# A change to a kernel

A Trainium2 kernel in raw Bass. Each change is traced through the code before it is run; then its result is given, and at the end why.

## The inputs

From the reference program:

~~~python
D_MODEL = 1024
BATCH = 1
SEQ = 256
DEPTH = 1
CHUNK = 64
ATTN_HEADS = 8
ATTN_KV_HEADS = 2
HEAD_DIM = 64
ATTN_WIDTH = ATTN_HEADS * HEAD_DIM
KV_WIDTH = ATTN_KV_HEADS * HEAD_DIM
ATTN_SCALE = HEAD_DIM ** -0.5
IDX_HEADS = 4
IDX_DIM = 64
IDX_ROPE_DIM = 32
IDX_SCALE = (IDX_HEADS ** -0.5) * (IDX_DIM ** -0.5)
IDX_TOPK_MAX = 256
QUERY_BLOCK = 128
POOL_GROUPS = 4
POOL_WINDOWS = (2, 4, 8, 16)
POOL_WIDTH = 512
POOL_GROUP_DIM = POOL_WIDTH // POOL_GROUPS
N_EXPERTS = 32
TOP_K = 4
EXPERT_DIM = D_MODEL
SWIGLU_ALPHA = 1.702
SWIGLU_LIMIT = 7.0
EXPERT_BLOCK = 256
ROPE_THETA = 10000.0
NORM_EPS = 1e-6
IN_SPLITS = (ATTN_WIDTH, KV_WIDTH, KV_WIDTH, IDX_HEADS * IDX_DIM, IDX_DIM, IDX_HEADS, POOL_WIDTH, D_MODEL, D_MODEL)
IN_WIDTH = ATTN_WIDTH + 2 * KV_WIDTH + IDX_HEADS * IDX_DIM + IDX_DIM + IDX_HEADS + POOL_WIDTH + 2 * D_MODEL
kernel_name = "hybrid_dsa_pool_moe_block"
_drawn_inputs = setup_inputs
def setup_inputs(seed: int = 0) -> dict:
    key = jax.random.key(seed)
    ks = jax.random.split(key, 24)
    L = DEPTH
    def normal(k, shape, scale):
        return jax.random.normal(k, shape, jnp.float32) * scale
    x = normal(ks[0], (BATCH, SEQ, D_MODEL), 1.0)
    offsets = jax.random.randint(ks[1], (BATCH, 1), 0, 16, dtype=jnp.int32) * CHUNK
    positions = jnp.arange(SEQ, dtype=jnp.int32)[None, :] + offsets
    return {
        "x": x,
        "positions": positions,
        "norm1_g": 1.0 + normal(ks[2], (L, D_MODEL), 0.05),
        "w_in": normal(ks[3], (L, D_MODEL, IN_WIDTH), D_MODEL ** -0.5),
        "q_norm_g": 1.0 + normal(ks[4], (L, HEAD_DIM), 0.05),
        "k_norm_g": 1.0 + normal(ks[5], (L, HEAD_DIM), 0.05),
        "idx_k_norm_g": 1.0 + normal(ks[6], (L, IDX_DIM), 0.05),
        "idx_k_norm_b": normal(ks[7], (L, IDX_DIM), 0.05),
        "w_branch_attn": normal(ks[8], (L, ATTN_WIDTH, D_MODEL), ATTN_WIDTH ** -0.5),
        "pool_mix_w": normal(ks[9], (L, POOL_GROUPS, POOL_GROUP_DIM, POOL_GROUP_DIM), POOL_GROUP_DIM ** -0.5),
        "pool_scale": 1.0 + normal(ks[10], (L, POOL_WIDTH), 0.05),
        "w_branch_pool": normal(ks[11], (L, POOL_WIDTH, D_MODEL), POOL_WIDTH ** -0.5),
        "w_out": normal(ks[12], (L, D_MODEL, D_MODEL), D_MODEL ** -0.5),
        "norm2_g": 1.0 + normal(ks[13], (L, D_MODEL), 0.05),
        "router_w": normal(ks[14], (L, D_MODEL, N_EXPERTS), D_MODEL ** -0.5),
        "router_b": normal(ks[15], (L, N_EXPERTS), 0.01),
        "w_gate_up": normal(ks[16], (L, N_EXPERTS, D_MODEL, 2 * EXPERT_DIM), D_MODEL ** -0.5),
        "b_gate_up": normal(ks[17], (L, N_EXPERTS, 2 * EXPERT_DIM), 0.02),
        "w_down": normal(ks[18], (L, N_EXPERTS, EXPERT_DIM, D_MODEL), EXPERT_DIM ** -0.5),
        "b_down": normal(ks[19], (L, N_EXPERTS, D_MODEL), 0.02),
    }
def setup_inputs(seed=0):
    import zlib
    import numpy as np
    out = dict(_drawn_inputs(seed))
    spreads = {}
    factors = {'q_norm_g': 2.762, 'b_gate_up': 5.549, 'b_down': 6.459}
    for name, (base, spread) in spreads.items():
        noise = np.random.default_rng([zlib.crc32(name.encode()), seed]).standard_normal(out[name].shape)
        drawn = base * np.exp(spread * noise) if base else spread * noise
        out[name] = __import__('jax').numpy.asarray(drawn.astype(out[name].dtype))
    for name, factor in factors.items():
        out[name] = (out[name] * factor).astype(out[name].dtype)
    return out
~~~

## The kernel

This version passes the check below. Parts that the changes do not touch are left out, as marked.

~~~python
import concourse.bass as bass
from concourse import mybir
from contextlib import ExitStack
P = 128
SEQ = 256
D = 1024
NB = SEQ // P
KC = D // P
HEADS, KV, HD = 8, 2, 64
IH, ID, IROPE = 4, 64, 32
CHUNK = 64
N_SEL = 64
GROUPS, PW = 4, 512
# ... lines 14 to 17 left out
BANK = 512
# ... lines 19 to 32 left out
HALVES = 12
PRE_UNITS = 24
EARLY = 5
UW = 4096
HW = 2048
# ... lines 38 to 49 left out
def block_kernel(nc, x_d, pos_d, w_in, w_a, w_b, w_out, mix_d, router_d, w_gu, w_dn, b_dn,
# ... lines 51 to 56 left out
    with ctx:
        def sb(name, width, dt=f32, parts=P):
            return ctx.enter_context(nc.sbuf_tensor(name, [parts, width], dt))
        def sem(name):
            return ctx.enter_context(nc.semaphore(name))
        def v3(ap, a):
            return ap.rearrange("p (a n) -> p a n", a=a)
# ... lines 64 to 70 left out
        half = [slot[s // 2][:, HW * (s % 2):HW * (s % 2) + HW] for s in range(HALVES)]
# ... lines 72 to 76 left out
        rel, pooledT_t = slot[9][:, 0:1024], slot[9][:, 1024:2048]
        bands_t, work_t = slot[9][:, 2048:3584], slot[9][:, 3584:4096]
        scr = sb("scr", 6144)
# ... lines 80 to 111 left out
        siga, sigp = v3(siga_t[:, :], NB), v3(sigp_t[:, :], NB)
# ... lines 113 to 119 left out
        attnT = v3(attnT_t, 4)
        s1, s2, s3, s4 = (v3(t, 4) for t in (pooledT_t[:, 0:512], pooledT_t[:, 512:1024], attnT_t[:, 0:512], attnT_t[:, 512:1024]))
        a11, a12, a21, a22 = hT[:, 0:4, 0:P], hT[:, 4:8, 0:P], hT[:, 0:4, P:2 * P], hT[:, 4:8, P:2 * P]
        gate_w = [[half[8], half[10], half[9], half[11]], [half[0], half[2], half[1], half[3]]]
        gate_t = [[xn_t[:, :], ptb[:, 0:HW]], [half[4], half[5]]]
        wo = [v3(slot[5][:, :], 4), v3(slot[2][:, :], 4)]
        out_w = [wo[0][:, :, 0:512], wo[0][:, :, 512:1024], wo[1][:, :, 0:512], wo[1][:, :, 512:1024]]
        out_t1, out_s1, out_u = v3(xn_t[:, :], 4), v3(sigp_t[:, 0:512], 4), sigp_t[:, 512:1024]
        stack, lgT = invf, sigp_t[:, 0:P]
# ... lines 129 to 134 stand in the diff
        mixw = v3(mixw_t[:, :], GROUPS)
        relu = v3(rel, 4)
        att = [v3(rel, HEADS), v3(xn_t[:, :], HEADS)]
# ... lines 138 to 140 left out
        mixedT, pooledT = v3(kqT_t, GROUPS), v3(pooledT_t, GROUPS)
# ... lines 142 to 154 left out
        bank = [ctx.enter_context(nc.psum_tensor(f"bank{j}", [P, BANK], f32)) for j in range(8)]
        PAIR = [(0, 1), (2, 3), (4, 5), (0, 1), (4, 5), (0, 1), (2, 3), (4, 5)]
        GATE_BANKS = [[bank[j] for j in (2, 3, 4, 5)], [bank[j] for j in (0, 1, 2, 3)]]
        TB = [bank[6], bank[7]]
        SUM = [[bank[4], bank[0]], [bank[5], bank[1]]]
        GB, DB, TU, XY, SB = bank[0:2], bank[2], [bank[3], bank[6]], bank[4:6], bank[7]
        unit_in = [sem(f"unit_in{s}") for s in range(HALVES)]
        unit_used = [sem(f"unit_used{s}") for s in range(HALVES)]
        sums_ready, part_ready = sem("sums_ready"), [sem("part_ready0"), sem("part_ready1")]
# ... lines 164 to 170 stand in the diff
        dn_in = [sem(f"dn_in{j}") for j in range(DN_SLOTS)]
        dn_used = [sem(f"dn_used{j}") for j in range(DN_SLOTS)]
        bgu_in, g2_in, turned_ready, turned_read = sem("bgu_in"), sem("g2_in"), sem("turned_ready"), sem("turned_read")
# ... lines 174 to 177 left out
        dve_step = sem("dve_step")
# ... lines 179 to 181 left out
        job_ready, job_read = sem("job_ready"), sem("job_read")
# ... lines 183 to 227 left out
        (TJ_X, TJ_K, TJ_QI, TJ_KI, TJ_L0, TJ_L1, TJ_Q, TJ_MIX, TJ_POOL, TJ_S0, TJ_S1,
         TJ_P0, TJ_P1, TJ_O, TJ_M, TJ_H2, TJ_R, TJ_RANK) = (
            0, 4, 5, 6, 7, 9, 11, 19, 21, 13, 15, 23, 25, 29, 31, ((35, 36), (40, 38)), (37, 41), (39, 42))
        BJ_WB = 4
        X2 = ((1, 2), (4, 3))
        def short_read(eng, n):
            eng.wait_ge(t_read[0], (n + 1) // 2)
            eng.wait_ge(t_read[1], n // 2)
# ... lines 236 to 243 stand in the diff
            def unit_free(u):
                if u < 8 and u % 2 == 1:
                    sp.wait_ge(job_ready, u + 1)
                elif u < 8:
# ... lines 248 to 264 stand in the diff
                sp.dma_start(v3(half[s][:, 0:w], k), src).then_inc(unit_in[s], 16)
            def load_gu(i, e):
                sp.dma_start(gu_slot[i][:, :], gu_src(e, i % 4)).then_inc(gu_in[i], 16)
            def load_dn(j, e):
                sp.dma_start(dn_slot[j][:, :], dn_src(e, j)).then_inc(dn_in[j], 16)
            def units_used(u):
                for i in range(2):
                    unit_free(u + i)
            src, w = pre_unit_src(0)
            first = v3(half[0][:, 0:w], 4)
            for h in range(2):
# ... lines 276 to 282 stand in the diff
            sp.sem_inc(gu_in[3], 16)
            for s in range(2):
                units_used(12 + 2 * s)
                load_gu(s, 0)
# ... lines 287 to 297 stand in the diff
            sp.dma_start(early[0], gu_src(0, 3)[:, 0:HW]).then_inc(early_in[0], 16)
            for j in range(DN_SLOTS):
                sp.wait_ge(prod_done, OUT_PROD + 6 + j)
# ... lines 301 to 376 left out
            for k in range(1, 16):
                sp.wait_ge(row_in[k - 1], 48 if k <= HALVES else 32)
            sp.wait_ge(out_done, 64)
        @block.gpsimd
        def _(pool_e):
            pool_e.wait_ge(unit_in[0], 16)
# ... lines 383 to 385 left out
            pool_e.wait_ge(unit_in[2], 16)
# ... lines 387 to 400 left out
        def _(act):
# ... lines 402 to 418 left out
            def job(j, dst):
                for b in range(NB):
                    act.wait_ge(job_ready, 2 * j + b + 1)
                    n = groups[j][1]
                    src = bank[PAIR[j][b]][:, 0:n]
                    nc.scalar.activation(dst[:, b, :], src, ACT.Copy, scale=small[:, 128 + b:129 + b]).then_inc(job_read, 1)
            def copy_p1(g, gate):
                act.wait_ge(prod_done, N_PROD * g + 1)
                nc.scalar.activation(gate[:, 0, 0:512], GATE_BANKS[g][0][:, :], ACT.Copy).then_inc(p1_copied, 1)
            def gate_rest(g, gate, b, half, count):
                act.wait_ge(prod_read, N_SUM * g + count)
                t = gate[:, b, 512 * half:512 * half + 512]
                nc.scalar.activation(t, t, ACT.Sigmoid, scale=small[:, 128 + b:129 + b]).then_inc(gate_done, 1)
            def tcopy(j, dst, n=BANK, func=ACT.Copy):
                act.wait_ge(t_ready, j + 1)
                src = TB[j % 2][:, 0:n]
                if len(dst.shape) == 3:
                    src = v3(src, dst.shape[1])
                if len(dst.shape) == 4:
                    src = v4(src, dst.shape[1], dst.shape[2])
                nc.scalar.activation(dst, src, func).then_inc(t_read[j % 2], 1)
# ... lines 440 to 447 left out
            tcopy(TJ_QI, qiT.rearrange("p k (b t) -> p b k t", b=NB))
            tcopy(TJ_KI, kiT_t[:, :], SEQ)
            for par in range(2):
                tcopy(TJ_L0 + par, relu[:, par::2, 0:P], 2 * P, ACT.Relu)
            act.wait_ge(relu_used, 1)
            for par in range(2):
                tcopy(TJ_L1 + par, relu[:, par::2, :], BANK, ACT.Relu)
            for b in range(NB):
                tcopy(TJ_Q + b, qT[:, :, b * P:b * P + P])
            copy_p1(1, sigp)
            for b in range(NB):
# ... lines 459 to 463 left out
                if b == 0:
                    for j in range(2):
                        tcopy(TJ_MIX + j, mixedT[:, 2 * j:2 * j + 2, :])
            gate_rest(0, siga, 0, 0, 4)
            gate_rest(0, siga, 0, 1, 5)
            tcopy(TJ_P0, PT[0][:, 0, 0:4, :])
            gate_rest(0, siga, 1, 1, 6)
            gate_rest(0, siga, 1, 0, 7)
            gate_rest(1, sigp, 0, 0, 4)
# ... lines 473 to 489 stand in the diff
            for b in range(NB):
                act.wait_ge(x2_ready, 2 * b + 2)
                nc.scalar.activation(xn[:, b, :], x[:, b, :], ACT.Square, accum_out=small[:, 128 + b:129 + b]).then_inc(xn_ready, 1)
# ... lines 493 to 495 left out
                nc.scalar.activation(xn[:, b, :].rearrange("p (h k f) -> p h k f", h=2, k=4),
                                     x[:, b, :].rearrange("p (h f k) -> p h k f", h=2, k=4),
                                     ACT.Copy, scale=small[:, 128 + b:129 + b]).then_inc(xn_ready, 1)
# ... lines 499 to 502 left out
            def copy_gu(e, through, acted):
                act.wait_ge(gu_done[e], through)
                act.wait_ge(act_ready, acted)
                nc.scalar.activation(gu_sb[:, 0:512], GB[0][:, :], ACT.Copy).then_inc(gu_copied[0], 1)
# ... lines 507 to 509 left out
            def copy_d(e, count):
                act.wait_ge(d_done, count)
                nc.scalar.activation(dsb[:, 512 * e:512 * e + 512], DB[:, :], ACT.Copy).then_inc(d_copied, 1)
            def pair(q, q1, q2, q3, last):
                act.wait_ge(done["S"], q)
                nc.scalar.activation(selgT, SB[:, :], ACT.Copy).then_inc(read["S"], 1)
# ... lines 516 to 530 left out
            nc.scalar.activation(gatesT, SB[:, 0:SEQ], ACT.Copy).then_inc(gatesT_read, 1)
# ... lines 532 to 536 left out
            nc.scalar.activation(dsb[:, 512:1024], SB[:, :], ACT.Copy).then_inc(last_copied, 1)
            for b in range(NB):
                act.wait_ge(sum_done, 2 * b + 1)
                nc.scalar.activation(x[:, b, 0:512], SUM[b][0][:, :], ACT.Copy).then_inc(out_ready[0], 1)
# ... lines 541 to 543 left out
        def _(dve):
            steps = [0]
            def step(ins):
                steps[0] += 1
                ins.then_inc(dve_step, 1)
                dve.wait_ge(dve_step, steps[0])
            V = nc.vector
            def root_and_reciprocal(col, n, scale, which):
                V.tensor_scalar(small[:, col:col + n], small[:, col:col + n], scale, EPS, ALU.mult, ALU.add).then_inc(ms_ready, 1)
# ... lines 553 to 555 left out
            def gained(j, c0, b, gain):
                dve.wait_ge(t_ready, j + 1)
                g = cols[:, gain + c0:gain + c0 + 4].unsqueeze(2).to_broadcast([P, 4, P])
                V.tensor_tensor(hT[:, c0:c0 + 4, b * P:b * P + P], v3(TB[j % 2][:, :], 4), g, ALU.mult).then_inc(t_read[j % 2], 1)
# ... lines 560 to 578 left out
            V.tensor_scalar(angs[3], angs[4], -1.0, TWO_PI / 4, ALU.mult, ALU.add).then_inc(trig_arg, 1)
# ... lines 580 to 609 left out
            dve.wait_ge(job_read, 2)
            head_squares(k4, KV, 132)
            V.tensor_tensor(s1, a21, a22, ALU.add).then_inc(sums_ready, 1)
            V.tensor_tensor(s3, a11, a21, ALU.subtract).then_inc(sums_ready, 1)
            dve.wait_ge(sums_ready, 2)
            V.tensor_tensor(s2, s1, a11, ALU.subtract).then_inc(sums_ready, 1)
            dve.wait_ge(sums_ready, 3)
            V.tensor_tensor(s4, a12, s2, ALU.subtract).then_inc(sums_ready, 1)
            def part(g, i):
                w11, w12, w21, w22 = gate_w[g]
                t1, t2 = gate_t[g]
# ... lines 621 to 623 left out
                if i == 0:
                    dve.wait_ge(unit_in[base], landed)
                    dve.wait_ge(unit_in[base + 2], landed)
                    if g == 1:
                        dve.wait_ge(job_ready, 6)
                elif i == 1:
                    dve.wait_ge(unit_in[base + 3], landed)
                elif i == 3:
                    dve.wait_ge(unit_in[base + 1], landed)
                    dve.wait_ge(prod_done, N_PROD * g + 1)
                if i > 0:
                    dve.wait_ge(part_ready[g], i)
                V.tensor_tensor(out, a, b, ALU.subtract).then_inc(part_ready[g], 1)
            dve.wait_ge(job_read, 4)
# ... lines 638 to 660 left out
            dve.wait_ge(job_read, 6)
# ... lines 662 to 671 left out
            def gate_sum(g, *which):
                b0, b1, b2, b3 = (t[:, :] for t in GATE_BANKS[g])
                gate = (siga, sigp)[g]
                c11, c12, c21, c22 = gate[:, 0, 0:512], gate[:, 0, 512:1024], gate[:, 1, 0:512], gate[:, 1, 512:1024]
                for i in which:
                    product, out, a, b = [(2, c21, b1, c11), (3, c22, b2, c21), (4, c21, b3, c21), (5, c11, b0, c11),
                                          (6, c12, b1, c22), (6, c22, b3, c22), (7, c21, b2, c21)][i]
                    dve.wait_ge(prod_done, N_PROD * g + product)
                    if i == 0:
                        dve.wait_ge(p1_copied, g + 1)
                    else:
                        dve.wait_ge(prod_read, N_SUM * g + i)
                    V.tensor_tensor(out, a, b, ALU.add).then_inc(prod_read, 1)
            for b in range(NB):
                nk = P * (b + 1)
# ... lines 687 to 704 left out
                step(V.tensor_scalar(pen[:, b, 0:nk], work[:, b, 0:nk], -3.395e38, -1.0e30, ALU.is_gt, ALU.mult))
                if b == 0:
                    gate_sum(0, 0, 1)
            for b in range(NB):
                nk = P * (b + 1)
                per = BANK // nk
# ... lines 711 to 713 left out
                for j in range(HEADS // per):
                    dve.wait_ge(t_ready, first + j + 1)
                    h0 = 4 * (j // 2) + j % 2 if b == 1 else j
                    V.scalar_tensor_tensor(out=att[b][:, h0:h0 + 2 * per - 1:2, :], in0=v3(TB[(first + j) % 2][:, :], per),
                                           scalar=SCALE, in1=pen[:, b, 0:nk].unsqueeze(1).to_broadcast([P, per, nk]),
                                           op0=ALU.mult, op1=ALU.add).then_inc(t_read[(first + j) % 2], 1)
# ... lines 720 to 724 left out
                V.tensor_scalar(mx, mx, -1.0, None, ALU.mult).then_inc(att_masked, 1)
                if b == 0:
                    gate_sum(0, 3, 4)
            def take_pooled(j):
                dve.wait_ge(t_ready, TJ_POOL + j + 1)
# ... lines 730 to 735 stand in the diff
                dve.wait_ge(att_exp, 8 * (b + 1))
                step(V.reciprocal(sums, sums))
# ... lines 738 to 761 stand in the diff
                    step(ins)
            ins.then_inc(stack_ready, 1)
            def out_part(i):
                w11, w12, w21, w22 = out_w
                out, a, b = [(out_t1, w12, w11), (w12, w22, w12), (w11, w22, out_t1), (w21, w21, w11)][i]
                if i == 0:
                    dve.wait_ge(t_ready, TJ_P1 + 4)
                    dve.wait_ge(unit_in[half_of(20)], 32)
                    dve.wait_ge(unit_in[half_of(21)], 32)
                else:
                    dve.wait_ge(out_part_ready, i)
                if i == 1:
                    dve.wait_ge(unit_in[half_of(22)], 32)
                    dve.wait_ge(unit_in[half_of(23)], 32)
# ... lines 776 to 827 stand in the diff
            tcopy(TJ_M + 1, hT[:, 4:8, 0:P])
            out_part(2)
            tcopy(TJ_M + 3, hT[:, 4:8, P:2 * P])
            tops = small[:, 204:220]
            iota4 = iota.unsqueeze(1).unsqueeze(1).to_broadcast([P, NB, 2, T])
            def out_sum(i):
                out, a, b, op = [(out_s1, a21, a22, ALU.add), (a21, a11, a21, ALU.subtract), (a11, out_s1, a11, ALU.subtract),
                                 (a12, a12, a11, ALU.subtract)][i]
# ... lines 836 to 839 left out
                if i >= 2:
                    dve.wait_ge(prod_done, OUT_PROD + i - 1)
                V.tensor_tensor(out, a, b, op).then_inc(out_sums_ready, 1)
            def out_add(*which):
                x11, x12, x21, x22 = x[:, 0, 0:512], x[:, 0, 512:1024], x[:, 1, 0:512], x[:, 1, 512:1024]
                u4 = sigp_t[:, 0:512]
                p2, p6, p5, p3, p7, p4 = (bank[k][:, :] for k in (1, 3, 2, 4, 5, 0))
                for i in which:
                    product, out, a, b = [(1, x11, out_u, x11), (2, x11, p2, x11), (4, out_u, p6, out_u), (4, u4, p5, out_u),
                                          (4, x12, u4, x12), (4, x22, u4, x22), (4, x21, out_u, x21), (5, x12, p3, x12),
                                          (6, x22, p7, x22), (6, x21, p7, x21), (7, x21, p4, x21)][i]
                    dve.wait_ge(prod_done, OUT_PROD + product)
# ... lines 852 to 855 left out
                    V.tensor_tensor(out, a, b, ALU.add).then_inc(out_added, 1)
# ... lines 857 to 859 left out
            def choose(b):
# ... lines 861 to 866 left out
                V.scalar_tensor_tensor(out=lgp[:, b, 0:E], in0=TB[j % 2][:, P:P + E], scalar=small[:, 128 + b:129 + b],
                                       in1=rows[:, R_RB:R_RB + E], op0=ALU.mult, op1=ALU.add).then_inc(t_read[j % 2], 1)
# ... lines 869 to 873 left out
                V.tensor_scalar(small[:, 190 + b:191 + b], tops[:, 8 * b:8 * b + 1], -1.0, None, ALU.mult).then_inc(lg_ready, 1)
# ... lines 875 to 894 left out
            V.tensor_scalar(first_off, TB[j % 2][:, P:P + E], BIG_RANK, None, ALU.add).then_inc(t_read[j % 2], 1)
# ... lines 896 to 906 left out
            V.tensor_tensor(rank[:, 1, :], TB[j % 2][:, 0:E], notm[:, 1, :], ALU.add).then_inc(t_read[j % 2], 1)
# ... lines 908 to 913 left out
            V.tensor_tensor(first_cnt, TU[0][:, 0:E], first_cnt, ALU.add).then_inc(count_read, 1)
# ... lines 915 to 921 left out
            V.tensor_scalar(n_t[:, 0:1], small[:, 223:224], float(PAIRS), float(PAIRS), ALU.mult, ALU.add).then_inc(n_ready, 1)
            dve.wait_ge(n_ready, 1)
            def make_gates():
# ... lines 925 to 928 left out
                V.tensor_tensor(gat, gex, small[:, 220:222].unsqueeze(2).to_broadcast([P, NB, E]), ALU.mult).then_inc(gates_ready, 1)
                dve.wait_ge(gates_ready, 1)
            def take_xgT(count):
                for h in range(2):
                    dve.wait_ge(done[f"X{h}"], count)
                    g = g2_t[:, 4 * h:4 * h + 4].unsqueeze(2).to_broadcast([P, 4, P])
                    V.tensor_tensor(xgT[:, 4 * h:4 * h + 4, :], v3(XY[h][:, :], 4), g, ALU.mult).then_inc(read[f"X{h}"], 1)
            def scale_gates(p, sels, made, made2, turned):
# ... lines 937 to 939 left out
                for b in range(NB):
                    g = gat[:, b, bass.ds(2 * p, 2)].unsqueeze(2).unsqueeze(2).to_broadcast([P, 2, 2, T])
                    V.tensor_tensor(selg[b], sel[:, b, :, :].unsqueeze(2).to_broadcast([P, 2, 2, T]),
                                    g, ALU.mult).then_inc(selg_ready, 1)
                rk = rank[:, :, bass.ds(2 * p, 2)]
                V.tensor_scalar(rk, rk, float(T), None, ALU.subtract).then_inc(rank_down, 1)
# ... lines 946 to 951 left out
            def swiglu(e, expert, cnt, cnt1):
                for h in range(2):
                    dve.wait_ge(done[f"T{h}"], cnt)
                    bias = bgu[:, bass.ds(expert, 1), 4 * h:4 * h + 4, :].rearrange("p e c g -> p (e c) g")
                    V.tensor_tensor(gu1[:, 4 * h:4 * h + 4, :, :], v4(TU[h][:, :], 4, 2),
                                    bias.unsqueeze(3).to_broadcast([P, 4, 2, T]), ALU.add).then_inc(read[f"T{h}"], 1)
# ... lines 958 to 963 left out
                V.scalar_tensor_tensor(out=up1, in0=up1, scalar=1.0, in1=gu1[:, :, 0, :],
                                       op0=ALU.add, op1=ALU.mult).then_inc(prod_ready, 1)
                dve.wait_ge(prod_ready, cnt)
                dve.wait_ge(sig_ready, cnt)
                V.tensor_tensor(actT[e], up1, sg, ALU.mult).then_inc(act_ready, 1)
                dve.wait_ge(act_ready, cnt1)
            def add_to_x(count):
                for j in range(4):
                    b, h = j // 2, j % 2
                    dve.wait_ge(done[f"Y{j}"], count)
                    V.tensor_tensor(x[:, b, 512 * h:512 * h + 512], XY[h][:, :], x[:, b, 512 * h:512 * h + 512],
                                    ALU.add).then_inc(read[f"Y{j}"], 1)
# ... lines 976 to 1005 left out
            for b in range(NB):
                dve.wait_ge(sum_done, 2 * b + 2)
                V.tensor_tensor(x[:, b, 512:1024], SUM[b][1][:, :], x[:, b, 512:1024], ALU.add).then_inc(out_ready[1], 1)
        @block.tensor
        def _(pe):
            MM = nc.tensor.matmul
# ... lines 1012 to 1024 left out
            def transposes(j, srcs):
                dst = t_job(j)
                for k, s in enumerate(srcs):
                    ins = nc.tensor.transpose(dst[:, k * P:k * P + P], s, ident)
                ins.then_inc(t_ready, 1)
            def unit(u):
                s = half_of(u)
                pe.wait_ge(unit_in[s], 16 * (u // HALVES + 1))
                return half[s]
            def half_tile(u):
                return half[half_of(u)]
# ... lines 1036 to 1046 stand in the diff
                n = groups[j][1]
                for half in range(2):
                    u = 2 * j + half
                    if u == 0:
                        pe.wait_ge(weights_begun, 16)
                    else:
                        unit(u)
                    w = v3(half_tile(u)[:, 0:4 * n], 4)
                    for b in range(NB):
                        for k in range(4):
                            kc = 4 * half + k
                            if (u, b, k) == (0, 0, 2):
                                unit(u)
                            for call in under.get(8 * half + 4 * b + k, ()):
                                call()
                            ins = MM(bank[PAIR[j][b]][:, 0:n], hT[:, kc, b * P:b * P + P], w[:, k, :],
                                     start=kc == 0, stop=kc == KC - 1)
                            if between is not None and (half, b, k) == (0, 0, 2):
                                between()
                        if between is not None and (half, b) == (0, 0):
                            short_read(pe, TJ_X + 3)
                        elif between is not None and (half, b) == (0, 1):
                            short_read(pe, TJ_X + 4)
                        if half == 0 and b == 1:
# ... lines 1071 to 1092 stand in the diff
            pe.wait_ge(ident_in, 16)
            def turn_x(b):
                for g in range(2):
                    pe.wait_ge(x_rest if (b, g) == (0, 1) else x_in[b], 16)
                    transposes(TJ_X + 2 * b + g, [x[:, b, (4 * g + k) * P:(4 * g + k + 1) * P] for k in range(4)])
            def turn_biases(ks):
                pe.wait_ge(bgu_in, 16)
                for k in ks:
                    for g in range(4):
                        ins = MM(DB[32 * g:32 * g + 32, k * P:k * P + P], ident[:, k::4],
# ... lines 1103 to 1119 left out
            def index_scores(b):
                short_read(pe, TJ_KI + 1)
                nk = P * (b + 1)
                j = (TJ_L0, TJ_L1)[b]
                dst = [t_job(j + par) for par in range(2)]
# ... lines 1125 to 1134 left out
            def scores(b, pair):
                short_read(pe, TJ_Q + 2)
                nk = P * (b + 1)
                per = BANK // nk
                j = (TJ_S0, TJ_S1)[b] + 2 * pair
                dst = [t_job(j + par) for par in range(2)]
# ... lines 1141 to 1148 left out
            def turn_probs(b, kb, g):
                pe.wait_ge(prob_ready, b + 1)
                transposes((TJ_P0, TJ_P1)[b] + 2 * kb + g,
                           [att[b][:, 4 * g + i, kb * P:kb * P + P] for i in range(4)])
            def mix(j):
                pe.wait_ge(late_in, 32)
                pe.wait_ge(job_read, 8)
                dst = t_job(TJ_MIX + j)
# ... lines 1157 to 1163 left out
            def pooled(j):
                short_read(pe, TJ_MIX + 2)
                dst = t_job(TJ_POOL + j)
# ... lines 1167 to 1170 left out
            def attended(b):
                short_read(pe, TJ_P1 + 4)
                dst = t_job(TJ_O + b)
                for kv in range(KV):
                    for par in range(2):
                        for kb in range(b + 1):
                            h0 = 4 * kv + par
                            ins = MM(dst[64 * par:64 * par + 64, kv * 2 * P:(kv + 1) * 2 * P],
                                     kvqi[:, kb, P + 64 * kv:P + 64 * kv + 64], PT[b][:, kb, h0:h0 + 3:2, :],
                                     start=kb == 0, stop=kb == b)
                ins.then_inc(t_ready, 1)
            def gates(g, under):
                b0, b1, b2, b3 = GATE_BANKS[g]
                w11, w12, w21, w22 = (v3(w, 4) for w in gate_w[g])
                t1, t2 = (v3(t, 4) for t in gate_t[g])
                t3, t4 = w12, w11
                def product(i, acc, lhs, rhs):
                    for k in range(4):
                        for call in under.get(4 * i + k, ()):
                            call()
                        ins = MM(acc[:, :], lhs[:, k, :], rhs[:, k, :], start=k == 0, stop=k == 3)
                    ins.then_inc(prod_done, 1)
                unit(8 + 4 * g)
                if g == 0:
                    pe.wait_ge(job_read, 4)
                else:
                    pe.wait_ge(job_read, 8)
                product(0, b0, a11, w11)
                pe.wait_ge(sums_ready, 4)
                pe.wait_ge(part_ready[g], 3)
                product(1, b1, s2, t2)
                if g == 0:
                    pe.wait_ge(job_read, 6)
                else:
                    pe.wait_ge(prod_read, 4)
                product(2, b2, s1, t1)
                if g == 1:
                    pe.wait_ge(prod_read, 5)
                product(3, b3, s3, t3)
                unit(9 + 4 * g)
                pe.wait_ge(p1_copied, g + 1)
                product(4, b0, a12, w21)
                unit(11 + 4 * g)
                pe.wait_ge(prod_read, N_SUM * g + 1)
                product(5, b1, s4, w22)
                pe.wait_ge(part_ready[g], 4)
                pe.wait_ge(prod_read, N_SUM * g + 2)
                product(6, b2, a22, t4)
            gates(0, {2: [turn_k], 4: [turn_qi], 6: [turn_ki], 9: [lambda: index_scores(0)], 12: [lambda: index_scores(1)],
                      18: [lambda: turn_q(0)], 20: [lambda: turn_q(1)]})
            gates(1, {4: [lambda: scores(0, 0)], 7: [lambda: scores(1, 0)], 11: [lambda: scores(1, 1)],
                      13: [lambda: mix(0)], 15: [lambda: mix(1)], 17: [lambda: pooled(0)], 19: [lambda: pooled(1)],
# ... lines 1223 to 1230 stand in the diff
                pe.wait_ge(merged_ready, MERGED[b, g])
                transposes(TJ_M + 2 * b + g, [siga[:, b, (4 * g + k) * P:(4 * g + k + 1) * P] for k in range(4)])
            def attention_branch():
# ... lines 1234 to 1262 stand in the diff
                    pe.wait_ge(x2_ready, X2[b][g])
                    transposes(TJ_H2[b][g], [x[:, b, (4 * g + k) * P:(4 * g + k + 1) * P] for k in range(4)])
            short_read(pe, TJ_M + 1)
            def router(b, g, last):
# ... lines 1267 to 1273 left out
                for k in range(4):
                    ins = MM(TB[j % 2][E * k:E * k + E, 0:P], rw[:, 4 * g + k, :], hT[:, 4 * g + k, 0:P], start=not last, stop=last)
                if last:
                    ins.then_inc(lgT_done, 1)
            def logits(b):
                pe.wait_ge(stack_ready, 1)
                pe.wait_ge(lgT_read, b + 1)
                MM(TB[TJ_R[b] % 2][:, P:P + E], lgT, stack, start=True, stop=True).then_inc(t_ready, 1)
            def ranks(b):
                pe.wait_ge(chosen_ready, b + 1)
                dst = t_job(TJ_RANK[b])
                if b == 0:
                    MM(dst[:, 0:E], tri, msk[:, b, :], start=True, stop=True)
                    MM(dst[:, P:P + E], ones, msk[:, b, :], start=True, stop=True).then_inc(t_ready, 1)
                else:
                    MM(dst[:, 0:E], tri, msk[:, b, :], start=True, stop=True).then_inc(t_ready, 1)
                    MM(TU[0][:, 0:E], ones, msk[:, b, :], start=True, stop=True).then_inc(count_ready, 1)
# ... lines 1291 to 1304 left out
            def out_projection(under):
                w11, t3, w21, w22 = out_w
                t2, t4 = w11, w21
                s3, s2, s4 = a21, a11, a12
                def product(i, acc, lhs, rhs):
                    for k in range(4):
                        for call in under.get(4 * i + k, ()):
                            call()
                        ins = MM(acc[:, :], lhs[:, k, :], rhs[:, k, :], start=k == 0, stop=k == 3)
                    ins.then_inc(prod_done, 1)
                pe.wait_ge(job_read, 2 * (BJ_WB + NB))
# ... lines 1316 to 1476 left out
            def pair(count, turn_no, first=False, last=False, with_bias=False, whole_b=False, whole_a=False, late_a=False):
# ... lines 1478 to 1482 left out
                between = [(4, lambda: gates_by_slot(q, q2, with_bias))]
                if with_bias:
                    between = [(2, lambda: gates_turned(q))] + between
                if first:
                    between = [(3, lambda: turn(q2, q))] + between
                else:
                    between = [(1, lambda: scatter_b(0, q, q2, q3)), (3, lambda: scatter_b(1, q, q2, q3))] + between
# ... lines 1490 to 1578 left out
~~~

## The check

Each version is built for the chip and then run in the instruction-level simulator with its race detector on. The run must end, and the outputs must be finite and agree with the reference within bounds. A version can fail by a data race, a semaphore race, a deadlock, NaN or inf, wrong values, a read of memory that it has not written, or a refusal by the build. The simulator fills memory that was never written with NaN and refuses most reads of bytes that still belong to an earlier tile.

## Change 1, to the kernel above

~~~diff
--- before.py
+++ after.py
@@ -129,6 +129,10 @@
         att_w = [v3(half[u], 2)[:, :, 512 * h:512 * h + 512] for u in (8, 9) for h in range(2)]
         att_t1, att_t2 = v3(slot[8][:, 0:1024], 2), v3(slot[8][:, 3072:4096], 2)
         att_s = [v3(kqT_t[:, 256 * i:256 * i + 256], 2) for i in range(4)]
+        pool_w = [v3(half[u], 2)[:, :, 512 * h:512 * h + 512] for u in (6, 7) for h in range(2)]
+        pool_t1, pool_t2 = v3(half[4][:, 0:1024], 2), v3(half[4][:, 1024:2048], 2)
+        pool_s = [v3(half[5][:, 256 * i:256 * i + 256], 2) for i in range(4)]
+        pool_a = [v3(pooledT_t, GROUPS)[:, 2 * k:2 * k + 2, b * P:b * P + P] for b in range(NB) for k in range(2)]
         att_p1, att_u2, att_u4 = hT_t[:, 0:512], hT_t[:, 1024:1536], hT_t[:, 1536:2048]
         att_a = [attnT[:, 2 * k:2 * k + 2, b * P:b * P + P] for b in range(NB) for k in range(2)]
         bands = v4(bands_t, GROUPS, 3)
@@ -164,7 +168,7 @@
         prod_done, prod_read = sem("prod_done"), sem("prod_read")
         out_sums_ready, out_part_ready, out_added = sem("out_sums_ready"), sem("out_part_ready"), sem("out_added")
         p1_copied, gate_done = sem("p1_copied"), sem("gate_done")
-        att_part, att_sum, att_prod, att_copied = sem("att_part"), sem("att_sum"), sem("att_prod"), sem("att_copied")
+        block_part, block_sum, block_prod, block_copied = sem("block_part"), sem("block_sum"), sem("block_prod"), sem("block_copied")
         gu_in = [sem(f"gu_in{s}") for s in range(GU_SLOTS)]
         big_in = [sem(f"big_in{t}") for t in range(4)]
         gu_used = [sem(f"gu_used{s}") for s in range(GU_SLOTS)]
@@ -236,8 +240,8 @@
         def half_of(u):
             return u if u < HALVES else (0, 1, 2, 3, 6, 7, 8, 9, 10, 11, 4, 5)[u - HALVES]
         N_PROD, N_SUM, OUT_PROD = 7, 7, 14
-        LAST_OF_BRANCH = {17: 2 * (BJ_WB + NB)}
-        ATT_PROD = 7
+        BLOCK_PROD, BLOCK_PART, BLOCK_COPY = 7, 4, 3
+        ATT_M, ATT_P, ATT_S, ATT_C = 7, 4, 4, 3
         block = ctx.enter_context(nc.Block())
         @block.sync
         def _(sp):
@@ -248,17 +252,11 @@
                     sp.wait_ge(unit_used[u], 1)
                 elif u < 16:
                     sp.wait_ge(prod_done, N_PROD * (u // 4 - 1))
-                elif u in LAST_OF_BRANCH:
-                    sp.wait_ge(job_ready, LAST_OF_BRANCH[u])
                 else:
-                    sp.wait_ge(unit_used[half_of(u)], 2 if u == 16 else 1)
+                    sp.wait_ge(unit_used[half_of(u)], 1)
             def pre_unit(u):
                 s = half_of(u)
-                if u >= 22:
-                    sp.wait_ge(prod_done, N_PROD + 3)
-                    if u == 23:
-                        sp.wait_ge(part_ready[1], 4)
-                elif u >= HALVES:
+                if HALVES <= u < 22:
                     unit_free(s)
                 src, w = pre_unit_src(u)
                 k = 4 if u < 16 else 2
@@ -276,7 +274,7 @@
                 sp.dma_start(x[:, 0, 512 * h:512 * h + 512], x_d[0:P, 512 * h:512 * h + 512]).then_inc((x_in[0], x_rest)[h], 16)
                 sp.dma_start(first[:, 2 * h:2 * h + 2, :], src[:, 2 * h:2 * h + 2, :]).then_inc((weights_begun, unit_in[0])[h], 16)
             sp.dma_start(x[:, 1, :], x_d[P:2 * P, :]).then_inc(x_in[1], 16)
-            for u in range(1, PRE_UNITS):
+            for u in range(1, PRE_UNITS - 2):
                 pre_unit(u)
             for j in range(DN_SLOTS):
                 sp.sem_inc(dn_in[j], 16)
@@ -287,11 +285,12 @@
             sp.wait_ge(t_ready, TJ_O + 2)
             load_gu(2, 0)
             load_gu(3, 2)
-            units_used(16)
+            sp.wait_ge(block_prod, BLOCK_PROD)
+            for u in range(PRE_UNITS - 2, PRE_UNITS):
+                pre_unit(u)
             load_gu(4, 1)
-            sp.wait_ge(job_ready, 2 * (BJ_WB + NB))
             load_gu(7, 1)
-            sp.wait_ge(att_prod, ATT_PROD)
+            sp.wait_ge(block_prod, ATT_M + BLOCK_PROD)
             load_gu(5, 1)
             load_gu(6, 1)
             sp.wait_ge(t_ready, TJ_M + 4)
@@ -473,17 +472,23 @@
             tcopy(TJ_P1, PT[1][:, 0, 0:4, :])
             gate_rest(1, sigp, 0, 1, 5)
             gate_rest(1, sigp, 1, 1, 6)
+            gate_rest(1, sigp, 1, 0, 7)
+            act.wait_ge(block_prod, 1)
+            nc.scalar.activation(att_p1, bank[4][:, :], ACT.Copy).then_inc(block_copied, 1)
             tcopy(TJ_P1 + 2, PT[1][:, 1, 0:4, :])
-            gate_rest(1, sigp, 1, 0, 7)
-            for b in range(NB):
-                tcopy(TJ_O + b, attnT[:, :, b * P:b * P + P])
-            def copy_att(product, dst):
-                act.wait_ge(att_prod, product)
-                nc.scalar.activation(dst, bank[2][:, :], ACT.Copy).then_inc(att_copied, 1)
-            copy_att(1, att_p1)
-            copy_att(3, att_u2)
+            act.wait_ge(block_prod, 3)
+            nc.scalar.activation(att_u2, bank[4][:, :], ACT.Copy).then_inc(block_copied, 1)
+            def copy_block(before, product, acc, dst):
+                act.wait_ge(block_prod, before + product)
+                nc.scalar.activation(dst, acc[:, :], ACT.Copy).then_inc(block_copied, 1)
+            tcopy(TJ_O, attnT[:, :, 0:P])
+            copy_block(0, 5, bank[4], att_u4)
+            tcopy(TJ_O + 1, attnT[:, :, P:2 * P])
+            copy_block(ATT_M, 1, bank[2], att_p1)
+            act.wait_ge(job_read, 2 * (BJ_WB + NB))
+            copy_block(ATT_M, 3, bank[2], att_u2)
             tcopy(TJ_M, hT[:, 0:4, 0:P])
-            copy_att(5, att_u4)
+            copy_block(ATT_M, 5, bank[2], att_u4)
             act.wait_ge(prod_done, OUT_PROD + 1)
             nc.scalar.activation(out_u, bank[0][:, :], ACT.Copy).then_inc(p1_copied, 1)
             tcopy(TJ_M + 2, hT[:, 0:4, P:2 * P])
@@ -730,6 +735,26 @@
                 V.tensor_tensor(pooledT[:, 2 * j:2 * j + 2, :], v3(TB[(TJ_POOL + j) % 2][:, :], 2),
                                 cols[:, P_PS + 2 * j:P_PS + 2 * j + 2].unsqueeze(2).to_broadcast([P, 2, SEQ]),
                                 ALU.mult).then_inc(t_read[(TJ_POOL + j) % 2], 1)
+            def block_part_of(before, i, ws, t1, t2):
+                w11, w12, w21, w22 = ws
+                out, a, b = [(t1, w12, w11), (w12, w22, w12), (t2, w22, t1), (w11, w21, t2)][i]
+                if i > 0:
+                    dve.wait_ge(block_part, before + i)
+                V.tensor_tensor(out, a, b, ALU.subtract).then_inc(block_part, 1)
+            def block_sum_of(before, i, a_blocks, sums):
+                t11, t12, t21, t22 = a_blocks
+                n1, n2, n3, n4 = sums
+                out, a, b, op = [(n1, t21, t22, ALU.add), (n3, t11, t21, ALU.subtract), (n2, n1, t11, ALU.subtract),
+                                 (n4, t12, n2, ALU.subtract)][i]
+                if i > 0:
+                    dve.wait_ge(block_sum, before + i)
+                V.tensor_tensor(out, a, b, op).then_inc(block_sum, 1)
+            def pool_part(i):
+                if i == 0:
+                    dve.wait_ge(prod_done, N_PROD + 3)
+                    dve.wait_ge(unit_in[half_of(16)], 32)
+                    dve.wait_ge(unit_in[half_of(17)], 32)
+                block_part_of(0, i, pool_w, pool_t1, pool_t2)
             for b in range(NB):
                 nk = P * (b + 1)
                 sums = small[:, 172 + 8 * b:180 + 8 * b]
@@ -738,24 +763,26 @@
                 V.tensor_tensor(att[b], att[b], sums.unsqueeze(2).to_broadcast([P, HEADS, nk]), ALU.mult).then_inc(prob_ready, 1)
                 if b == 0:
                     gate_sum(1, 0, 1, 2)
-                    for j in range(2):
-                        take_pooled(j)
+                    pool_part(0)
+                    take_pooled(0)
+                    pool_part(2 - 1)
+                    take_pooled(1)
                     part(1, 3)
             def tcopy(j, dst):
                 dve.wait_ge(t_ready, j + 1)
                 V.tensor_copy(dst, v3(TB[j % 2][:, :], 4)).then_inc(t_read[j % 2], 1)
             gate_sum(1, 3, 4, 5)
             tcopy(TJ_P0 + 1, PT[0][:, 0, 4:8, :])
+            pool_part(2)
             gate_sum(1, 6)
             tcopy(TJ_P1 + 1, PT[1][:, 0, 4:8, :])
+            for i in range(4):
+                block_sum_of(0, i, pool_a, pool_s)
             tcopy(TJ_P1 + 3, PT[1][:, 1, 4:8, :])
             dve.wait_ge(gate_done, 8)
-            def gated(j0, b, gate):
-                j = j0 + b
-                for h in range(2):
-                    dve.wait_ge(job_ready, 2 * j + 1 + h)
-                    V.tensor_tensor(gate[:, b, 512 * h:512 * h + 512], bank[PAIR[j][h]][:, :],
-                                    gate[:, b, 512 * h:512 * h + 512], ALU.mult).then_inc(job_read, 1)
+            def gated(b, h, branch_out):
+                gate = sigp[:, b, 512 * h:512 * h + 512]
+                V.tensor_tensor(gate, branch_out, gate, ALU.mult).then_inc(job_read, 1)
             for c in range(3):
                 ins = V.tensor_tensor(stack, ident[:, 0:E] if c == 0 else stack, ident[:, E * c + E:E * c + 2 * E], ALU.add)
                 if c < 2:
@@ -776,52 +803,58 @@
                 elif i >= 2:
                     dve.wait_ge(prod_done, OUT_PROD + i - 1)
                 V.tensor_tensor(out, a, b, ALU.subtract).then_inc(out_part_ready, 1)
-            def att_parts(i):
-                w11, w12, w21, w22 = att_w
-                out, a, b = [(att_t1, w12, w11), (w12, w22, w12), (att_t2, w22, att_t1), (w11, w21, att_t2)][i]
+            def att_part_of(i):
                 if i == 0:
                     dve.wait_ge(unit_in[half_of(18)], 32)
                     dve.wait_ge(unit_in[half_of(19)], 32)
-                else:
-                    dve.wait_ge(att_part, i)
-                if i == 3:
-                    dve.wait_ge(att_prod, 1)
-                V.tensor_tensor(out, a, b, ALU.subtract).then_inc(att_part, 1)
+                elif i == 3:
+                    dve.wait_ge(block_prod, ATT_M + 1)
+                block_part_of(ATT_P, i, att_w, att_t1, att_t2)
             def att_sums(i):
-                t11, t12, t21, t22 = att_a
-                n1, n2, n3, n4 = att_s
-                out, a, b, op = [(n1, t21, t22, ALU.add), (n3, t11, t21, ALU.subtract), (n2, n1, t11, ALU.subtract),
-                                 (n4, t12, n2, ALU.subtract)][i]
                 if i == 0:
                     short_read(dve, TJ_O + 2)
-                else:
-                    dve.wait_ge(att_sum, i)
-                V.tensor_tensor(out, a, b, op).then_inc(att_sum, 1)
+                block_sum_of(ATT_S, i, att_a, att_s)
             def merge(b, h, branch_out):
                 cols_of = slice(512 * h, 512 * h + 512)
                 step(V.tensor_tensor(siga[:, b, cols_of], branch_out, siga[:, b, cols_of], ALU.mult))
                 V.tensor_tensor(siga[:, b, cols_of], siga[:, b, cols_of], sigp[:, b, cols_of], ALU.add).then_inc(merged_ready, 1)
-            gated(BJ_WB, 0, sigp)
-            for i in range(3):
-                att_parts(i)
-            out_part(0)
+            dve.wait_ge(block_copied, 1)
+            dve.wait_ge(block_prod, 1)
+            pool_part(3)
+            dve.wait_ge(block_prod, 2)
+            step(V.tensor_tensor(att_p1, bank[5][:, :], att_p1, ALU.add))
+            gated(0, 0, att_p1)
+            for i in range(2):
+                att_part_of(i)
+            dve.wait_ge(block_copied, 2)
+            dve.wait_ge(block_prod, 4)
+            step(V.tensor_tensor(att_u2, bank[0][:, :], att_u2, ALU.add))
+            att_part_of(2)
+            dve.wait_ge(block_copied, 3)
+            step(V.tensor_tensor(att_u4, bank[0][:, :], att_u4, ALU.add))
+            gated(1, 1, att_u4)
+            dve.wait_ge(block_prod, 6)
+            step(V.tensor_tensor(att_u2, bank[1][:, :], att_u2, ALU.add))
+            gated(1, 0, att_u2)
             for i in range(4):
                 att_sums(i)
-            gated(BJ_WB, 1, sigp)
+            dve.wait_ge(block_prod, 7)
+            gated(0, 1, bank[4][:, :])
+            att_part_of(3)
+            out_part(0)
             dve.wait_ge(job_read, 2 * (BJ_WB + NB))
-            att_parts(3)
-            out_part(1)
-            dve.wait_ge(att_copied, 1)
-            dve.wait_ge(att_prod, 2)
+            dve.wait_ge(block_copied, ATT_C + 1)
+            dve.wait_ge(block_prod, ATT_M + 2)
             step(V.tensor_tensor(att_p1, bank[3][:, :], att_p1, ALU.add))
             merge(0, 0, att_p1)
-            dve.wait_ge(att_copied, 2)
-            dve.wait_ge(att_prod, 4)
+            out_part(1)
+            dve.wait_ge(block_copied, ATT_C + 2)
+            dve.wait_ge(block_prod, ATT_M + 4)
             step(V.tensor_tensor(att_u2, bank[4][:, :], att_u2, ALU.add))
-            dve.wait_ge(att_copied, 3)
+            dve.wait_ge(block_copied, ATT_C + 3)
             step(V.tensor_tensor(att_u4, bank[4][:, :], att_u4, ALU.add))
             merge(1, 1, att_u4)
-            dve.wait_ge(att_prod, 7)
+            dve.wait_ge(block_prod, ATT_M + 7)
             merge(0, 1, bank[2][:, :])
             step(V.tensor_tensor(att_u2, bank[5][:, :], att_u2, ALU.add))
             merge(1, 0, att_u2)
@@ -1036,11 +1069,7 @@
             def free_unit(u, ins):
                 ins.then_inc(unit_used[half_of(u)], 1)
             def free_banks(j):
-                if j == BJ_WB:
-                    pe.wait_ge(prod_read, N_SUM)
-                elif j == BJ_WB + 1:
-                    pe.wait_ge(prod_read, N_SUM + 5)
-                elif j >= 3:
+                if j >= 3:
                     pe.wait_ge(job_read, 2 * (j - 2))
             def projection(j, between=None, under={}):
                 free_banks(j)
@@ -1071,22 +1100,11 @@
                             free_unit(u, ins)
                         if half == 1:
                             ins.then_inc(job_ready, 1)
-            def branch(b, j0, u0, nk, lhs, between=()):
-                j = j0 + b
-                free_banks(j)
-                for k in range(nk):
-                    for at, call in between:
-                        if k == at:
-                            call()
-                    u = u0 + k // 2
-                    w = v3(unit(u)[:, :], 2)
-                    for h in range(2):
-                        ins = MM(bank[PAIR[j][h]][:, :], lhs[:, k, b * P:b * P + P], w[:, k % 2, 512 * h:512 * h + 512],
-                                 start=k == 0, stop=k == nk - 1)
-                        if k == nk - 1:
-                            ins.then_inc(job_ready, 1)
-                    if b == NB - 1 and k % 2 == 1 and k < nk - 1:
-                        free_unit(u, ins)
+            def block_product(acc, lhs, rhs, fresh):
+                for k in range(2):
+                    ins = MM(acc[:, :], lhs[:, k, :], rhs[:, k, :], start=fresh and k == 0, stop=k == 1,
+                             skip_group_check=not fresh)
+                ins.then_inc(block_prod, 1)
             zeros = nc.const_aps.tensor(0.0, [P, 256], f32)
             for _ in range(4):
                 MM(bank[5][:, 0:256], zeros[:, 0:P], zeros, start=True, stop=True)
@@ -1223,8 +1241,32 @@
                       21: [lambda: turn_probs(0, 0, 0)], 23: [lambda: turn_probs(0, 0, 1)],
                       25: [lambda: turn_probs(1, 0, 0)], 27: [lambda: turn_probs(1, 0, 1)]})
             short_read(pe, TJ_POOL + 2)
-            branch(0, BJ_WB, 16, 4, pooledT, ((1, lambda: turn_probs(1, 1, 0)), (2, lambda: turn_probs(1, 1, 1))))
-            branch(1, BJ_WB, 16, 4, pooledT, ((0, lambda: attended(0)), (2, lambda: attended(1))))
+            def pooling_branch():
+                w11, t3, w21, w22 = pool_w
+                t11, t12, t21, t22 = pool_a
+                n1, n2, n3, n4 = pool_s
+                pe.wait_ge(prod_read, N_SUM)
+                unit(16)
+                block_product(bank[4], t11, w11, True)
+                turn_probs(1, 1, 0)
+                unit(17)
+                block_product(bank[5], t12, w21, True)
+                turn_probs(1, 1, 1)
+                pe.wait_ge(block_copied, 1)
+                pe.wait_ge(block_part, 3)
+                pe.wait_ge(block_sum, 4)
+                block_product(bank[4], n2, pool_t2, False)
+                pe.wait_ge(prod_read, 2 * N_SUM)
+                block_product(bank[0], n3, t3, True)
+                attended(0)
+                pe.wait_ge(block_copied, 2)
+                block_product(bank[4], n1, pool_t1, False)
+                attended(1)
+                pe.wait_ge(block_part, 4)
+                block_product(bank[1], t22, w11, True)
+                pe.wait_ge(block_copied, 3)
+                block_product(bank[4], n4, w22, False)
+            pooling_branch()
             short_read(pe, TJ_O + 2)
             MERGED = {(0, 0): 1, (0, 1): 3, (1, 0): 4, (1, 1): 4}
             def turn_merged(b, g):
@@ -1234,29 +1276,23 @@
                 w11, t3, w21, w22 = att_w
                 t11, t12, t21, t22 = att_a
                 n1, n2, n3, n4 = att_s
-                def product(acc, lhs, rhs, fresh):
-                    for k in range(2):
-                        ins = MM(acc[:, :], lhs[:, k, :], rhs[:, k, :], start=fresh and k == 0, stop=k == 1,
-                                 skip_group_check=not fresh)
-                    ins.then_inc(att_prod, 1)
-                pe.wait_ge(prod_read, 2 * N_SUM)
                 unit(18)
-                product(bank[2], t11, w11, True)
+                block_product(bank[2], t11, w11, True)
                 unit(19)
-                product(bank[3], t12, w21, True)
-                pe.wait_ge(att_copied, 1)
-                pe.wait_ge(att_part, 3)
-                pe.wait_ge(att_sum, 4)
-                product(bank[2], n2, att_t2, False)
-                pe.wait_ge(job_read, 2 * (BJ_WB + 1))
-                product(bank[4], n3, t3, True)
-                pe.wait_ge(att_copied, 2)
-                product(bank[2], n1, att_t1, False)
+                block_product(bank[3], t12, w21, True)
+                pe.wait_ge(block_copied, ATT_C + 1)
+                pe.wait_ge(block_part, ATT_P + 3)
+                pe.wait_ge(block_sum, ATT_S + 4)
+                block_product(bank[2], n2, att_t2, False)
+                pe.wait_ge(job_read, 2 * (BJ_WB + NB))
+                block_product(bank[4], n3, t3, True)
+                pe.wait_ge(block_copied, ATT_C + 2)
+                block_product(bank[2], n1, att_t1, False)
                 turn_merged(0, 0)
-                pe.wait_ge(att_part, 4)
-                product(bank[5], t22, w11, True)
-                pe.wait_ge(att_copied, 3)
-                product(bank[2], n4, w22, False)
+                pe.wait_ge(block_part, ATT_P + 4)
+                block_product(bank[5], t22, w11, True)
+                pe.wait_ge(block_copied, ATT_C + 3)
+                block_product(bank[2], n4, w22, False)
             attention_branch()
             def turn_x2(b, halves):
                 for g in halves:
~~~

### Trace

1. Hunks in order.
 - Names `pool_w` (halves 6, 7), `pool_t1`/`pool_t2` (half 4), `pool_s` (half 5), `pool_a` (pooledT).
 - `att_*` semaphores become `block_*`, shared by both branches, with offsets ATT_M=7, ATT_P=4, ATT_S=4, ATT_C=3.
 - SP: units 22 and 23 move behind `block_prod` 7; `units_used(16)` and the `job_ready` 12 wait go.
 - ACT: copies of bank 4 into `att_p1`, `att_u2`, `att_u4` for pooling, then bank 2 copies into the same three for attention; a `job_read` 12 wait is added.
 - DVE: `pool_part`, block sums and a new `gated(b, h, branch_out)`; `att_part_of` and `out_part` move.
 - PE: `branch` becomes `pooling_branch`, seven products over banks 4, 5, 0, 1; the attention products take offsets.

2. Arithmetic of pooling. P1=t11·w11 goes to bank 4 and t12·w21 to bank 5; c11 is their sum. Product 3 adds n2·t2 onto bank 4, giving U2. Product 4 puts n3·t3 in bank 0. Product 5 adds n1·t1, giving U4. Product 6 puts t22·(w21−t2) in bank 1. Product 7 adds n4·w22, giving c12. DVE forms c22=U4+bank 0 and c21=U2+bank 0+bank 1. The same order of parts and sums gives Winograd's result with signs consistent, since w11 becomes w21−t2.

3. Does accumulation survive? Product 1 has `start=True` in bank 4; products 3, 5 and 7 have `fresh` False, so they never clear bits. The Trainium skill's page on PSUM says a matmul without first_mm adds where the bit is set. Product 1 set all 512 columns. ACT reads between do not alter the bits. PE waits `block_copied` 1, 2 and 3 before products 3, 5 and 7, so reads of bank 4 do not meet its writes.

4. Banks. `prod_read` 7 frees banks 4 and 5 from gate 0; `prod_read` 14 frees banks 0 and 1 from gate 1 before product 4, and also banks 2 and 3. DVE reads bank 0 at `block_prod` 4 and bank 1 at 6, while PE works in other banks. Attention's bank 4 and bank 5 writes follow `job_read` 12 (eight from jobs 0..3 plus four from `gated`). Every pooled bank has been read by then.

5. Scratch in halves 4 and 5. Gate 1 uses half 5 as t2 in its second product and half 4 as t1 in its third. `pool_part(0)` waits `prod_done` 7+3=10, after both. `pool_s` is written later still. Units 22 and 23 load at `block_prod` 7, after products 5, 3 and 7 have read `pool_t1`, `pool_t2` and `pool_s`. Product 6 waits `block_part` 4, so the DVE reads precede the load too.

6. Overwriting w11: `pool_part(3)` follows `dve.wait_ge(block_prod, 1)`, and product 1 is the only reader of the old w11. Product 6 waits `block_part` 4. The intermediate parts wait `block_part` 1, 2, 3. Half 6 and half 7 arrivals are awaited at 32.

7. Do the pooled sums read finished `pooledT`? There is no explicit `short_read`. DVE waits `t_ready` 25 and 27 for jobs 24 and 26 first. Job 24 shares a transpose bank with job 22, whose DVE reader increments `t_read` as it writes pooledT; job 23 pairs with 21. The body of `t_job` is left out, but reuse of the bank needs those reads. No fault is shown here.

8. Deadlock test. PE products 1 and 2 need only units and `prod_read` 7. Product 3 needs `block_part` 3 and `block_sum` 4, both issued by DVE before it waits on `block_copied`; the DVE wait at `tcopy(TJ_P1 + 3)` is fed by `turn_probs(1, 1, 1)`, issued before PE stops for product 3. ACT handles TJ_P1+2, TJ_O and TJ_O+1 in PE's order. DVE's `att_sums(0)` needs TJ_O+1 read by ACT, which precedes ACT's `job_read` 12 wait. `att_part_of(3)` needs `block_prod` 8, which PE reaches without DVE's later work. No cycle appears.

9. Reuse of the copied blocks. Pooling: DVE runs `step(... bank[5], att_p1, ALU.add)` and `gated(0, 0, att_p1)`, which reads `hT_t[:, 0:512]` and raises `job_read` to 9. Attention: ACT runs `copy_block(ATT_M, 1, bank[2], att_p1)`, writing the same 512 columns after `block_prod` ≥ 8. The added `act.wait_ge(job_read, 2 * (BJ_WB + NB))` comes one line after that copy. Does something else order the DVE accesses before the write?

10. Causes of `block_prod` 8, walked backwards. Product 8 follows `short_read(pe, TJ_O + 2)`, whose last two reads are ACT's, and `unit(18)`, a DMA arrival. Product 7 waits `block_copied` 3, raised by ACT after `block_prod` 5. Product 6 waits `block_part` 4, raised by `pool_part(3)`. On DVE, `pool_part(3)` stands before the `att_p1` addition and `gated(0, 0, ...)`. Nothing PE waited on comes from DVE later than `pool_part(3)`; `prod_read` 14, `block_sum` 4 and the transpose reads are earlier.

11. ACT's own waits before the copy: `block_prod` 1, 3 and 5, `t_ready` up to 31, then `block_prod` 8. None is raised by DVE. So DVE may be adding into or reading `att_p1` while ACT writes it. If DVE is late, P1 of attention lands in the pooled product or is overwritten by the pooled addition. Queue order does not help, because the engines differ and the skill's architecture page says they synchronize only through semaphores.

12. The other two buffers. `att_u2` and `att_u4` get attention's copies only after the `job_read` 12 wait. `job_read` 12 is raised by `gated(0, 1, bank[4])`, after all DVE uses. Those close; only `att_p1` lies outside the wait.

13. Shared counters: `block_part` and `block_sum` rise on DVE only, `block_prod` on PE only, `block_copied` on ACT only, so offsets 4, 4, 7 and 3 match their totals.

14. Weighing: algebra, banks, counters and progress hold. The write of `att_p1` at `block_prod` 8 against DVE's addition and read at `job_read` 9 has no ordering chain on any schedule, whichever side happens to come first. A race detector would be expected to report this before any value comparison. Wrong values are only a timing-dependent consequence.

Verdict before the run: it fails with a data race (chance of passing: 7 in 100).

### Result

The version failed with a data race.

~~~text
RaceCondition: Single-core race (core 0)
WRITE(scr) without proper synchronization with prior op READ(scr) which is DVE instruction #171, but this WRITE is only synchronized with DVE instructions through #169.
Prior Instruction I-1092 : DVE TensorTensor wait:S[dve_step]>=80 out=[dt.float32@scr_set+4096:[[6144, 128], [1, 512]]] in=[dt.float32@scr_set:[[6144, 128], [1, 512]], dt.float32@scr_set+4096:[[6144, 128], [1, 512]]] op=AluOpType.mult  update:S[job_read]++1
Current Instruction I-561 : ACT Activation wait:S[block_prod]>=8 out=[dt.float32@scr_set:[[6144, 128], [1, 512]]] in=[dt.float32@bank2_set:[[512, 128], [1, 512]], 0, 1, 0] func=ActivationFunctionType.Copy  update:S[block_copied]++1
~~~

## Trying a fix

Steps 9 to 11 found it: the WRITE, I-561, is ACT's `copy_block(ATT_M, 1, bank[2], att_p1)`, waiting only for `block_prod` 8. The READ, I-1092, is DVE's multiply in `gated(0, 0, att_p1)`, raising `job_read`. The added `job_read` 12 wait must precede that copy.

~~~diff
--- before.py
+++ after.py
@@ -485,6 +485,6 @@
             copy_block(0, 5, bank[4], att_u4)
             tcopy(TJ_O + 1, attnT[:, :, P:2 * P])
+            act.wait_ge(job_read, 2 * (BJ_WB + NB))
             copy_block(ATT_M, 1, bank[2], att_p1)
-            act.wait_ge(job_read, 2 * (BJ_WB + NB))
             copy_block(ATT_M, 3, bank[2], att_u2)
             tcopy(TJ_M, hT[:, 0:4, 0:P])
~~~

`job_read` 12 follows all four `gated` calls, so every pooled use of `att_p1`, `att_u2` and `att_u4` precedes attention's copies. No cycle appears: DVE reaches 12 with `block_copied` 3, `block_prod` 7 and ACT's TJ_O + 1 read, all before the moved wait, and `att_part_of(3)` comes after it. The remaining risk is a second race behind this one, in left-out aliases such as `slot[8]` or the earlier `load_gu(7, 1)`. Chance of passing: 84 in 100.

The patched version passed the check.

The pass confirms that `job_read` 12, awaited before attention's first copy, closes the reported race without a deadlock in the simulator; the patched version was not run on a chip. It cures the fault but adds more order than needed: the last DVE use of the pooled `att_p1` raises `job_read` to 9. What is given up is the overlap of that copy with the last three `gated` multiplies. `att_u2` and `att_u4` were already guarded.

## Why change 1 failed

The Trainium skill's architecture page gives the rule: the engines synchronize only through semaphores. The copy's data semaphore counts matmul products, so it covers DVE only as far as PE had waited on DVE, directly or through a chain of waits. Before the change the pooling branch never used `att_p1`: its `gated` read the PSUM banks directly, and attention was the only branch that put a product there.

A chip is exposed too. A late DVE would multiply attention's product into the pooled block, or add into it; that outcome was not run.

The trace in hindsight. The trace's forecast was right, and steps 9 to 11 decided it.

Step 11 is false where it says of "ACT's own waits before the copy" that "None is raised by DVE". ACT also waits in `gate_rest(1, sigp, 1, 0, 7)` for `prod_read` 14, which DVE raises in `gate_sum(1, 6)`. That precedes `pool_part(3)`, so the finding stands. Step 6 calls product 1 "the only reader of the old w11", but `pool_part(0)` on DVE reads it too, as the operand of `w12 - w11`. The `block_part` waits order that read before `pool_part(3)`, so no fault follows. Step 8 says that PE products 1 and 2 "need only units and `prod_read` 7", but `short_read(pe, TJ_POOL + 2)` stands before product 1, and `turn_probs(1, 1, 0)`, with its `prob_ready` 2 wait, stands before product 2. Those waits are met without any block product, so no cycle follows.

Step 7 rested on the left-out body of `t_job`, and step 8 found no cycle. The patched version's pass agrees with both in the simulator, and also with steps 3, 4 and 13 on accumulation, banks and counters, but settles nothing about the chip.

To carry over. When a change lets an earlier phase borrow scratch that a later phase's first copy overwrites, check that every use of the scratch by the earlier phase is ordered before that copy, by a wait on it or through a chain of waits, and trace the copy's data semaphore back to the last instruction it really covers on the reading engine.
